# A change to a kernel

A Trainium2 kernel in Tile. Each change is traced through the code before it is run; then its result is given, and at the end why.

## The inputs

From the reference program:

~~~python
D_MODEL = 1024
BATCH = 1
SEQ = 256
DEPTH = 2
N_BRANCH = 4
BRANCH_W = D_MODEL // 4
POOL_WINDOWS = (2, 4, 8, 16)
POOL_GW = BRANCH_W // len(POOL_WINDOWS)
CONV_W = 3
DA_HEADS = 4
DA_HEAD_DIM = BRANCH_W // (2 * DA_HEADS)
DA_V_DIM = 2 * DA_HEAD_DIM
ROPE_THETA = 10000.0
Q_BLOCK = 128
SG_CHUNK = 128
SG_GROUPS = 4
SG_GW = BRANCH_W // SG_GROUPS
N_GROUPS = 4
EXPERTS_PER_GROUP = 4
N_EXPERTS = N_GROUPS * EXPERTS_PER_GROUP
TOP_K = 2
EXPERT_HIDDEN = 256
IN_COLS = BRANCH_W + 3 * BRANCH_W + 3 * BRANCH_W + 2 * BRANCH_W + N_BRANCH * D_MODEL
LN_EPS = 1e-5
NEG_INF = -1e30
DEEPNORM_ALPHA = (2 * DEPTH) ** 0.25
DEEPNORM_BETA = (8 * DEPTH) ** -0.25
kernel_name = 'hybrid_gated_pool_conv_diffattn_sgmlp_hmoe'
_drawn_inputs = setup_inputs
def setup_inputs(seed: int = 0) -> dict:
    key = jax.random.key(seed)
    ks = jax.random.split(key, 32)
    f32 = jnp.float32
    L = DEPTH
    def nrm(k, shape, scale):
        return jax.random.normal(k, shape, f32) * scale
    return {
        'x': nrm(ks[0], (BATCH, SEQ, D_MODEL), 1.0),
        'w_in': nrm(ks[1], (L, D_MODEL, IN_COLS), D_MODEL ** -0.5),
        'pool_w': nrm(ks[2], (L, len(POOL_WINDOWS), POOL_GW, POOL_GW), POOL_GW ** -0.5),
        'pool_scale': 1.0 + nrm(ks[3], (L, BRANCH_W), 0.02),
        'conv_w': nrm(ks[4], (L, CONV_W, BRANCH_W), CONV_W ** -0.5),
        'lam_q1': nrm(ks[5], (L, DA_HEAD_DIM), 0.1),
        'lam_k1': nrm(ks[6], (L, DA_HEAD_DIM), 0.1),
        'lam_q2': nrm(ks[7], (L, DA_HEAD_DIM), 0.1),
        'lam_k2': nrm(ks[8], (L, DA_HEAD_DIM), 0.1),
        'subln_g': 1.0 + nrm(ks[9], (L, DA_V_DIM), 0.02),
        'sg_ln_g': 1.0 + nrm(ks[10], (L, BRANCH_W), 0.02),
        'sg_ln_b': nrm(ks[11], (L, BRANCH_W), 0.02),
        'sg_w': nrm(ks[12], (L, SG_GROUPS, SG_CHUNK, SG_CHUNK), SG_CHUNK ** -0.5),
        'sg_b': 1.0 + nrm(ks[13], (L, SG_GROUPS, SG_CHUNK), 0.02),
        'w_branch': nrm(ks[14], (L, N_BRANCH, BRANCH_W, D_MODEL), BRANCH_W ** -0.5),
        'w_o': nrm(ks[15], (L, D_MODEL, D_MODEL), D_MODEL ** -0.5 * DEEPNORM_BETA),
        'ln1_g': 1.0 + nrm(ks[16], (L, D_MODEL), 0.02),
        'ln1_b': nrm(ks[17], (L, D_MODEL), 0.02),
        'w_rg': nrm(ks[18], (L, D_MODEL, N_GROUPS), D_MODEL ** -0.5),
        'b_rg': nrm(ks[19], (L, N_GROUPS), 0.01),
        'w_re': nrm(ks[20], (L, N_GROUPS, D_MODEL, EXPERTS_PER_GROUP), D_MODEL ** -0.5),
        'b_re': nrm(ks[21], (L, N_GROUPS, EXPERTS_PER_GROUP), 0.01),
        'w_gate': nrm(ks[22], (L, N_EXPERTS, D_MODEL, EXPERT_HIDDEN), D_MODEL ** -0.5),
        'w_up': nrm(ks[23], (L, N_EXPERTS, D_MODEL, EXPERT_HIDDEN), D_MODEL ** -0.5),
        'w_down': nrm(ks[24], (L, N_EXPERTS, EXPERT_HIDDEN, D_MODEL), EXPERT_HIDDEN ** -0.5 * DEEPNORM_BETA),
        'ln2_g': 1.0 + nrm(ks[25], (L, D_MODEL), 0.02),
        'ln2_b': nrm(ks[26], (L, D_MODEL), 0.02),
    }
def setup_inputs(seed=0):
    import zlib
    import numpy as np
    out = dict(_drawn_inputs(seed))
    spreads = {}
    factors = {'pool_scale': 8.0,
     'lam_q1': 3.562,
     'lam_k1': 3.184,
     'lam_q2': 3.397,
     'lam_k2': 6.155,
     'subln_g': 7.321,
     'sg_ln_g': 31.405,
     'sg_ln_b': 29.984,
     'sg_b': 21.436,
     'b_rg': 6.313,
     'b_re': 25.624}
    for name, (base, spread) in spreads.items():
        noise = np.random.default_rng([zlib.crc32(name.encode()), seed]).standard_normal(out[name].shape)
        drawn = base * np.exp(spread * noise) if base else spread * noise
        out[name] = __import__('jax').numpy.asarray(drawn.astype(out[name].dtype))
    for name, factor in factors.items():
        out[name] = (out[name] * factor).astype(out[name].dtype)
    return out
~~~

## The kernel

This version passes the check below. Parts that the changes do not touch are left out, as marked.

~~~python
import math
from contextlib import ExitStack, nullcontext
import numpy as np
import concourse.bass as bass
import concourse.tile as tile
from concourse import mybir
from concourse._compat import with_exitstack
F32 = mybir.dt.float32
F32R = mybir.dt.float32r
BF16 = mybir.dt.bfloat16
I32 = mybir.dt.int32
AF = mybir.ActivationFunctionType
OP = mybir.AluOpType
AX = mybir.AxisListType
L = 2
S = 256
D = 1024
P = 128
KD = D // P
ALPHA = (2 * L) ** 0.25
EPS = 1e-5
NU = 81
SCALE = 32 ** -0.5
# ... lines 24 to 29 stand in the diff
FIRST = CYCLE + 3
WARM = 10
FIRST_E = 33
C_COS, C_SIN, C_RC, C_IOTA, C_PERM, C_ID, C_REV, C_15 = 0, 256, 512, 544, 800, 928, 1056, 1060
C_N = 1076
W_PS, W_CW, W_SB, W_R, W_WS, W_PW, W_G1, W_B1 = 0, 2, 8, 12, 172, 684, 940, 948
W_N = 956
B_SUB, B_SG, B_SBB, B_R, B_LAM = 0, 256, 512, 768, 788
B_N = 916
def unit_names():
    n = [("p", c) for c in ("u", "vv", "v", "q", "k", "pool", "gb", "gc", "h")]
    for half in range(2):
        for bi, br in enumerate((0, 1, 3, 2)):
            n += [("t", br, half, 0), ("t", br, half, 1)]
            if bi % 2 == 0:
                n.append(("b", br, {0: 1, 3: 2}[br], half))
    n += [("o", kh, half) for kh in range(2) for half in range(2)]
    n += [("g", e, kh) if kh < 2 else ("d", e) for e in range(NE) for kh in range(3)]
    return n
@with_exitstack
def trunk(ctx: ExitStack, tc: tile.TileContext, x, xT, wu, rows, brow, lnp, cst, ut, out):
    nc = tc.nc
    V, A, G, T = nc.vector, nc.scalar, nc.gpsimd, nc.tensor
    dp = ctx.enter_context(tc.tile_pool(name="dp", bufs=1, space=bass.MemoryType.DRAM))
    x2d = dp.tile([P, 2, D], F32, name="x2d")
    cp = ctx.enter_context(tc.tile_pool(name="cp", bufs=1))
    raw_p = ctx.enter_context(tc.tile_pool(name="raw", bufs=RAW))
    sp_p = ctx.enter_context(tc.tile_pool(name="sp", bufs=SPL))
    mp = ctx.enter_context(tc.tile_pool(name="mp", bufs=1))
    big = ctx.enter_context(tc.tile_pool(name="big", bufs=1))
    sm = ctx.enter_context(tc.tile_pool(name="sm", bufs=2))
# ... lines 61 to 64 left out
    def nm(s):
        uid[0] += 1
        return f"{s}{uid[0]}"
    def f32(ap):
        return ap.bitcast(F32)
    def split(src, hi, lo, eng=V):
        A.copy(hi, src)
        eng.tensor_tensor(lo, src, f32(hi), op=OP.subtract)
    def psum():
        return ps_mm.tile([P, 512], F32, tag="mm", name=nm("mm"))
    def psumd():
        return ps_dn.tile([P, 512], F32, tag="dn", name=nm("dn"))
    def psum2():
        return [psumd(), psumd()]
    def psums():
        return ps_sm.tile([P, 512], F32, tag="sm", name=nm("ps"))
    class Unit:
        def __init__(self, l, i, pieces=1, raw=None):
            self.raw = raw if raw is not None else raw_p.tile([P, 2048], F32, tag="raw", name=nm("raw"))
            for q in range(pieces):
                c = slice(q * 2048 // pieces, (q + 1) * 2048 // pieces)
# ... lines 86 to 88 left out
        def quarter(self, q):
            if q % 2 == 0:
                hl = sp_p.tile([P, 2, 1024], F32R, tag="sp", name=nm("sp"))
                self.parts[q // 2] = (hl[:, 0], hl[:, 1])
            c = slice(q % 2 * 512, q % 2 * 512 + 512)
            split(self.raw[:, q * 512:(q + 1) * 512], *(h[:, c] for h in self.parts[q // 2]))
        def half(self, q, eng=None):
            if q not in self.parts:
                eng = eng or (G if q in self.pool else V)
                hl = sp_p.tile([P, 2, 1024], F32R, tag="sp", name=nm("sp"))
                hi, lo = hl[:, 0], hl[:, 1]
                split(self.raw[:, q * 1024:(q + 1) * 1024], hi, lo, eng)
# ... lines 101 to 106 left out
    def begin():
        xr = raw_p.tile([P, 2048], F32, tag="raw", name=nm("xr"))
        thi = big.tile([P, KD, S], F32R, tag="thi", name=nm("thi"))
        tlo = big.tile([P, KD, S], F32R, tag="tlo", name=nm("tlo"))
        u = Unit(0, 0, 0)
        for q in range(4):
            c = slice(q * 512, (q + 1) * 512)
            k = slice(q * 2, q * 2 + 2)
            nc.sync.dma_start(xr[:, c], xT[:, c])
            nc.sync.dma_start(u.raw[:, c], wu[0][:, c])
            split(xr[:, c].rearrange("p (k t) -> p k t", t=S), thi[:, k, :], tlo[:, k, :])
# ... lines 118 to 121 left out
    pw_ = psumd()
    for _ in range(WARM):
        T.matmul(pw_, warm[:, :P], warm, start=True, stop=True)
    u_, *first = begin()
    early = [u_, Unit(0, 1, 2), Unit(0, 2), Unit(0, 3)]
    cs = cp.tile([P, C_N], F32, name="cs")
    utb = cp.tile([P, 2, P], BF16, name="utb")
    with tc.issue_after(early[3].load.ins):
        nc.sync.dma_start(cs, cst)
        nc.sync.dma_start(utb, ut)
    oneb = cp.tile([P, P], BF16, name="oneb")
    G.memset(oneb, 1.0)
    onef = cp.tile([P, P], F32, name="onef")
    G.memset(onef, 1.0)
    cos = cs[:, C_COS:C_COS + 256]
    sin = cs[:, C_SIN:C_SIN + 256]
    rc = cs[:, C_RC:C_RC + 32].rearrange("p (j t) -> p j t", j=2)
    iota = cs[:, C_IOTA:C_IOTA + 256]
    ident = cs[:, C_ID:C_ID + 128]
    rev = cs[:, C_REV:C_REV + 4]
    down15 = cs[:, C_15:C_15 + 16]
    identb = cp.tile([P, P], BF16, name="identb")
    G.tensor_copy(identb, ident)
    maskb = utb[:, 1, :]
    idr = cp.tile([P, P], F32R, name="idr")
    G.tensor_copy(idr, ident)
    def rstd_of(var, n, tag):
        v = sm.tile([P, n], F32, tag=tag + "v", name=nm("v"))
        V.tensor_scalar(v, var, EPS, None, op0=OP.add)
        y = sm.tile([P, n], F32, tag=tag + "y", name=nm("y"))
        V.tensor_scalar(y.bitcast(I32), v.bitcast(I32), -0.5, 1597463007.0, op0=OP.mult, op1=OP.add)
        hv = sm.tile([P, n], F32, tag=tag + "hv", name=nm("hv"))
        V.tensor_scalar(hv, v, -0.5, None, op0=OP.mult)
        for _ in range(3):
            a = sm.tile([P, n], F32, tag=tag + "a", name=nm("a"))
# ... lines 157 to 161 left out
            y2 = sm.tile([P, n], F32, tag=tag + "y2", name=nm("y2"))
            V.scalar_tensor_tensor(y2, a, 1.5, y, op0=OP.add, op1=OP.mult)
            y = y2
        return y
    def three(ps, pairs, first=True, last=True):
        n = len(pairs) * 3
        i = 0
        for ah, al, bh, bl in pairs:
            for a, b in ((ah, bh), (al, bh), (ah, bl)):
                T.matmul(ps, a, b, start=(first and i == 0), stop=(last and i == n - 1))
                i += 1
    def stats(src, tag, w):
        st = sm.tile([P, len(src), 6], F32, tag=tag + "st", name=nm("st"))
        for i, s_ in enumerate(src):
            V.bn_stats(st[:, i, :], s_)
        mv = sm.tile([P, 2], F32, tag=tag + "mv", name=nm("mv"))
        V.bn_aggr(mv, st)
        return mv, rstd_of(mv[:, 1:2], 1, tag)
    def manual():
        return tc.manual_schedule(engines={mybir.EngineType.PE, mybir.EngineType.Activation, mybir.EngineType.DVE})
    HS = [slice(0, 512), slice(512, 1024)]
# ... lines 183 to 188 left out
    def tr4(src, t, half, ks=range(4)):
        tp = psums()
        for k in ks:
            T.transpose(tp[:, k * P:(k + 1) * P], src[:, t, (half * 4 + k) * P:(half * 4 + k + 1) * P], ident)
        return tp.rearrange("p (k c) -> p k c", k=4)[:, ks[0]:ks[-1] + 1, :]
    def row_to_channels(src, dst, t, half, ks=range(4)):
        A.copy(dst[:, half * 4 + ks[0]:half * 4 + ks[-1] + 1, t * P:(t + 1) * P], tr4(src, t, half, ks))
    def row_to_parts(src, hi, lo, t, half):
        d = (slice(None), slice(half * 4, half * 4 + 4), slice(t * P, (t + 1) * P))
        split(tr4(src, t, half), hi[d], lo[d])
    class Norm:
        def __init__(self, st, mv=None):
            t_ = lambda s_, w=1: sm.tile([P, w], F32, tag="ln" + s_, name=nm("n" + s_))
# ... lines 202 to 206 left out
            V.tensor_scalar(self.v, self.mv[:, 1:2], EPS, None, op0=OP.add)
            V.tensor_scalar(self.y.bitcast(I32), self.v.bitcast(I32), -0.5, 1597463007.0, op0=OP.mult, op1=OP.add)
# ... lines 209 to 211 left out
        def newton(self):
            V.scalar_tensor_tensor(self.a, self.y, self.hv[:, 0:1], self.y, op0=OP.mult, op1=OP.mult)
            V.scalar_tensor_tensor(self.y, self.a, 1.5, self.y, op0=OP.add, op1=OP.mult)
# ... lines 215 to 217 left out
        def offset(self):
            self.nmr = sm.tile([P, 1], F32, tag="lnnmr", name=nm("nmr"))
            V.tensor_tensor(self.nmr, self.nmu, self.y, op=OP.mult)
        def scale(self, xs, g, src):
            return V.scalar_tensor_tensor(xs, src, self.mv[:, 0:1], g, op0=OP.subtract, op1=OP.mult)
        def shift(self, xs, b):
            return V.scalar_tensor_tensor(xs, xs, self.y[:, 0:1], b, op0=OP.mult, op1=OP.add)
    class Router:
        def __init__(self, nrm, sw, lg, t):
            self.nrm, self.sw, self.lg, self.t = nrm, sw, lg, t
        def new(self, s_, shape, dt=F32):
            return sm.tile([P] + shape, dt, tag="r" + s_, name=nm("r" + s_))
        def first(self, s_, src, w):
# ... lines 231 to 234 left out
            V.tensor_tensor(c, src, m[:, :, None].to_broadcast([P, w, 4]), op=OP.is_equal)
# ... lines 236 to 315 left out
    def expert_act(ps, gate, si=None):
        si = si or act_tile()
# ... lines 318 to 320 left out
    def parts_of(ps, yy=None):
        yy = parts_tile() if yy is None else yy
        split(ps, yy[:, 0], yy[:, 1])
        return yy
    def tail(l, x_in, mhi, mlo, rw, wg, sw, unit, last):
        tks = [slice(0, P), slice(P, 2 * P)]
        x1 = big.tile([P, 2, D], F32, tag="xtok", name=nm("x1"))
        nc.sync.dma_start(x1, x_in)
        gb1 = load_norm(l, 0)
        rT = big.tile([P, KD, S], F32, tag="acc", name=nm("rT"))
# ... lines 331 to 341 left out
        at = {f_: i for i, f_ in enumerate(feed)}
# ... lines 343 to 355 left out
                        r = big.tile([P, 2048], F32, tag="acc", name=nm("w1"))
                    else:
                        r = None if (i if i < 8 else i - FIRST) % CYCLE in range(RAW) else sp_p.tile([P, 2048], F32, tag="sp", name=nm("wr"))
                    us.append(Unit(l, FIRST_E + 3 * feed[i][0] + feed[i][1], raw=r))
        two = []
# ... lines 361 to 364 left out
        def out_part(t, kh, half):
            three(po[t][half], [(mhi[:, 4 * kh + k, tks[t]], mlo[:, 4 * kh + k, tks[t]], *wo[kh, half][k]) for k in range(4)],
                  first=(kh == 0), last=(kh == 1))
# ... lines 368 to 373 left out
        def res(t, half, st, qs=(0, 1)):
            c = slice(half * 512 + qs[0] * 256, half * 512 + qs[-1] * 256 + 256)
            ps = po[t][half] if len(qs) == 2 else quarter[qs[0]]
# ... lines 377 to 379 left out
        def parts(t, half, n_):
            xs = x1[:, t, HS[half]]
# ... lines 382 to 396 left out
        def slots(t, e0, n):
            V.tensor_tensor(Q[t][:, e0:e0 + n, :], iota[:, None, :CAP].to_broadcast([P, n, CAP]),
                            rts[t].s16[:, e0:e0 + n, None].to_broadcast([P, n, CAP]), op=OP.is_equal)
        xg = [None, None]
        pgs = {}
        def gather(c, k, t):
            if xg[c] is None:
                xg[c] = mp.tile([P, KD, 512], F32, tag="T16b" if c == 0 else "T16a", name=nm("xg"))
            if t == 0:
                pgs[k] = psumd() if c or k in (4, 6) else psums() if k == 5 else psum()
# ... lines 407 to 409 left out
        def gathered(c, k):
            g_, b_ = rw[:, W_G1 + k:W_G1 + k + 1], rw[:, W_B1 + k:W_B1 + k + 1]
            if k % 2 == 0:
                A.activation(xg[c][:, k, :], pgs[k], AF.Identity, bias=b_, scale=g_)
            else:
                V.tensor_scalar(xg[c][:, k, :], pgs[k], g_, b_, op0=OP.mult, op1=OP.add)
        look(8)
        def keep_warm(q, n, ps):
            for _ in range(n):
                T.matmul(ps, idr, q[:, 0:8, :].rearrange("p e s -> p (e s)"), start=True, stop=True)
        with manual():
            st = [sm.tile([P, 4, 6], F32, tag=f"lnst{t}", name=nm("st")) for t in range(2)]
# ... lines 422 to 426 left out
            row_to_channels(x1, rT, 0, 0)
# ... lines 428 to 430 left out
            row_to_channels(x1, rT, 0, 1)
            lg0 = psumd()[:, :20]
# ... lines 433 to 436 left out
            logits(lg0, 0, range(KD))
# ... lines 438 to 445 left out
            row_to_channels(x1, rT, 1, 0)
# ... lines 447 to 449 left out
            lg1 = psumd()[:, :20]
            logits(lg1, 1, range(4))
            row_to_channels(x1, rT, 1, 1, range(0, 2))
            gather(0, 0, 0)
            res(1, 1, st[1], (1,))
            row_to_channels(x1, rT, 1, 1, range(2, 4))
# ... lines 456 to 472 left out
            for k in range(4):
                gather(0, k, 1)
                gathered(0, k)
            for k in range(4, 8):
                if k > 6:
                    gather(0, k, 0)
                gather(0, k, 1)
                gathered(0, k)
            slots(1, 8, 8)
# ... lines 482 to 489 stand in the diff
                for p_ in range(NP):
                    for t in range(2):
                        T.matmul(gp[:, p_, :], Q[t][:, 2 * p_:2 * p_ + 2, :].rearrange("p e s -> p (e s)"),
                                 rts[t].gh[:, 2 * p_:2 * p_ + 2, :].rearrange("p a b -> p (a b)"), start=(t == 0), stop=(t == 1))
                for j in range(2):
                    r = slice(j * CAP, (j + 1) * CAP)
                    V.tensor_reduce(gs[r, :], gp[r, :, 2 * j:2 * j + 2], axis=AX.X, op=OP.add)
            def counts():
                cn = psumd()[:, :16]
# ... lines 499 to 507 stand in the diff
                V.tensor_scalar(oh, key, top[:, i:i + 1], None, op0=OP.is_equal)
                for t in range(2):
                    sg = sm.tile([P, 2], F32, tag="osg", name=nm("osg"))
                    for j, v in enumerate((rts[t].s16, rts[t].g16)):
# ... lines 512 to 519 stand in the diff
                for j, w in enumerate((ww[:, 0:2048], ww[:, 2048:4096], wd)):
                    nc.sync.dma_start(w, wu[bass.ds(eu + j, 1)].rearrange("a p c -> p (a c)"))
            def gu(p, kh, ps):
                w = [raw(2 * p + j, kh) for j in range(2)]
                for k in range(4):
                    for j in range(2):
                        c = (p % 4) * P + j * CAP
                        T.matmul(ps[j * CAP:(j + 1) * CAP, :], xg[p // 4][:, 4 * kh + k, c:c + CAP],
                                 w[j][:, k * 512:(k + 1) * 512], start=(kh == 0 and k == 0), stop=(kh == 1 and k == 3))
            def down(p, aT, pd, halves=(0, 1)):
                w = [raw(2 * p + j, 2) for j in range(2)]
                for half in halves:
                    for k in range(2):
                        for j in range(2):
                            c = slice(j * CAP, (j + 1) * CAP)
                            T.matmul(pd[half][c, :], aT[:, k, c], w[j][:, k * 1024 + half * 512:k * 1024 + (half + 1) * 512],
                                     start=(k == 0), stop=(k == 1))
            def scatter(p, qt, yy, halves=(0, 1), ts=(0, 1)):
                for half in halves:
                    for t in ts:
                        for i in range(2):
                            T.matmul(acc[t][half], qt[:, tks[t]], yy[half][:, i], start=(p == 0 and i == 0), stop=(p == NP - 1 and i == 1))
            def residual_parts(t):
                hl = big.tile([P, 2, D], F32R, tag="acc", name=nm("hl"))
                A.mul(hl[:, 0], x1[:, t, :], ALPHA)
                V.scalar_tensor_tensor(hl[:, 1], x1[:, t, :], ALPHA, f32(hl[:, 0]), op0=OP.mult, op1=OP.subtract)
                return hl
            def residual_mm(t, hl):
                for half in range(2):
                    for i in range(2):
                        T.matmul(acc[t][half], idr, hl[:, i, HS[half]], start=False, stop=False)
            def start(p):
                ps = psums()
                gu(p, 0, ps)
                return ps
            def turn(p, si, todo=None, qt=None):
                tp = psums()
                for t in range(2):
                    T.transpose(tp[:, tks[t]], f32(Q[t][:, 2 * p:2 * p + 2, :].rearrange("p e s -> p (e s)")), ident)
                if todo:
                    scatter(*todo)
                for j in range(2):
                    T.transpose(tp[:, S + j * P:S + (j + 1) * P], si[:, j * P:(j + 1) * P], ident)
                aT = mp.tile([P, 2, P], F32, tag="aT", bufs=2, name=nm("aT"))
                A.copy(aT, tp[:, S:].rearrange("p (j q) -> p j q", j=2))
                qt = qt or slots_tile()
                A.copy(qt, tp[:, :S])
                return qt, aT
            def end(p, ps, si=None):
                gu(p, 1, ps)
                return expert_act(ps, gs[:, p:p + 1], si)
            def out_(p, qt, aT):
                pd = [psumd(), psumd()]
                down(p, aT, pd)
                return p, qt, [parts_of(pd[half]) for half in range(2)]
            ps = start(0)
            gu(0, 1, ps)
            slot_gates()
            si = expert_act(ps, gs[:, 0:1])
            counts()
            for t in range(2):
                for half in range(2):
                    xs = x1[:, t, HS[half]]
                    V.tensor_tensor(xs, xs, gb1[0][:, HS[half]], op=OP.mult)
                    V.tensor_tensor(xs, xs, gb1[1][:, HS[half]], op=OP.add)
            acc = None
            todo = None
            more = {1: (0, 1, 2, 3), 2: (4, 5, 6, 7)}
            def pair(p, si, todo, ps=None):
                ps = ps or start(p + 1)
                qt, aT = turn(p, si)
                if todo:
                    scatter(*todo)
                si = end(p + 1, ps)
                for k in more.get(p, ()):
                    for t in range(2):
                        gather(1, k, t)
                    gathered(1, k)
                return si, out_(p, qt, aT)
            si, todo = pair(0, si, None)
            acc = [[psum(), psum()] for _ in range(2)]
            for p in range(1, 4):
# ... lines 602 to 607 stand in the diff
            spare(0, CAP, fq, fg)
            ww = mp.tile([P, 4096], F32, tag="T16b", name=nm("ow"))
            wd = big.tile([P, 2048], F32, tag="thi", name=nm("od"))
        with tc.If(most > 16 * CAP + 15):
            fetch(0, ww, wd)
        with manual():
            hl = residual_parts(0)
            si, todo = pair(4, si, todo)
            residual_mm(0, hl)
            hl = residual_parts(1)
            si, todo = pair(5, si, todo)
            residual_mm(1, hl)
            gb2 = big.tile([P, 2, D], F32, tag="acc", name=nm("lnp"))
            nc.sync.dma_start(gb2, lnp[l, 2:4].partition_broadcast(P))
            ps = start(7)
            scatter(*todo)
        look(limit)
        qt, si7, yy = slots_tile(), act_tile(), [parts_tile() for _ in range(2)]
        def turn6():
            return turn(6, si, qt=qt)[1]
        def end6():
            end(7, ps, si7)
        def out6(aT, half):
# ... lines 631 to 649 stand in the diff
            if not last:
                nhi = big.tile([P, KD, S], F32R, tag="thi", name=nm("nhi"))
                nlo = big.tile([P, KD, S], F32R, tag="tlo", name=nm("nlo"))
            def split_next(n):
                for i in n if not last else ():
                    for q in range(2):
                        us[len(feed) + i].half(q, G)
            split_next((0, 1))
            if not last:
                keep_warm(Q[0], 18, psumd())
            st = [sm.tile([P, 2, 6], F32, tag=f"lnst{t}", name=nm("st")) for t in range(2)]
# ... lines 661 to 665 left out
            def scale(n_, t, half):
                n_.scale(y[:, t, HS[half]], gb2[:, 0, HS[half]], acc[t][half])
# ... lines 668 to 677 left out
            for half in range(2):
                V.bn_stats(st[0][:, half, :], acc[0][half])
            if last:
                sq = sm.tile([P, 6], F32, tag="sq", name=nm("sq"))
                mv = sq[:, 4:6]
                for half in range(2):
                    A.activation(y[:, 1, HS[half]], acc[1][half], AF.Identity, accum_out=sq[:, half:half + 1])
                n0 = Norm(st[0])
                nmu = sm.tile([P, 1], F32, tag="nmu2", name=nm("nmu"))
                V.tensor_scalar(nmu, sq[:, 0:1], sq[:, 1:2], -1.0 / D, op0=OP.add, op1=OP.mult)
                n0.newton()
                for half in range(2):
                    A.activation(y[:, 1, HS[half]], acc[1][half], AF.Square, bias=nmu, accum_out=sq[:, 2 + half:3 + half])
                scale(n0, 0, 0)
                for half in range(2):
                    ys = y[:, 1, HS[half]]
                    A.activation(ys, acc[1][half], AF.Identity, bias=nmu)
# ... lines 695 to 699 left out
                A.mul(ys, ys, n0.y)
                V.tensor_scalar(mv[:, 1:2], sq[:, 2:3], sq[:, 3:4], 1.0 / D, op0=OP.add, op1=OP.mult)
# ... lines 702 to 705 left out
                G.tensor_tensor(ys, ys, gb2[:, 1, HS[0]], op=OP.add)
# ... lines 707 to 712 left out
                done(1, 1)
            else:
                norm2(0)
                for half in range(2):
                    V.bn_stats(st[1][:, half, :], acc[1][half])
                    done(0, half)
                split_next((2, 3))
                norm2(1)
                for half in range(2):
# ... lines 722 to 798 stand in the diff
        def unit():
            i = nxt_u[0]
            nxt_u[0] += 1
            if i < len(early):
                return early[i]
            return Unit(l, i)
        lam_init = 0.8 - 0.6 * math.exp(-0.3 * l)
        tks = [slice(0, P), slice(P, 2 * P)]
        merged = big.tile([P, 2, D], F32, tag="acc", name=nm("acc"))
        mhi = mlo = None
        if True:
# ... lines 810 to 819 left out
            ps = {}
            for i, q, t in [(i, q, t) for i in range(2) for q in range(4) for t in range(2)] if l == 0 else \
                    [(i, q, t) for t in range(2) for i in range(2) for q in range(4)]:
                if q == 0:
                    ps[i, t] = psum()[:, :256]
                w = us[i].views(q // 2, 4)[q % 2 * 2:q % 2 * 2 + 2]
                three(ps[i, t], [(thi[:, 2 * q + k, tks[t]], tlo[:, 2 * q + k, tks[t]], *w[k]) for k in range(2)],
                      first=(q == 0), last=(q == 3))
                if q == 3:
                    A.activation(uv[:, t, i * 256:(i + 1) * 256], ps[i, t], AF.Gelu_apprx_tanh)
            u = unit()
            pv = [psum()[:, :256] for _ in range(2)]
            for q in range(2):
                for t in range(2):
                    three(pv[t], [(thi[:, 4 * q + k, tks[t]], tlo[:, 4 * q + k, tks[t]], *w) for k, w in enumerate(u.views(q, 4))],
                          first=(q == 0), last=(q == 1))
            for t in range(2):
                A.copy(vt[:, t, :], pv[t])
            wr = rw[:, W_R:W_R + 160].rearrange("p (k c) -> p k c", k=KD)
            wg = big.tile([P, KD, 40], F32, tag="wg", name=nm("wg"))
            V.tensor_tensor(wg[:, :, 0:20], wr, rw[:, W_G1:W_G1 + 8, None].to_broadcast([P, KD, 20]), op=OP.mult)
            V.tensor_tensor(wg[:, :, 20:40], wr, rw[:, W_B1:W_B1 + 8, None].to_broadcast([P, KD, 20]), op=OP.mult)
            wsum = sm.tile([P, 40], F32, tag="wsum", name=nm("wsum"))
            V.tensor_reduce(wsum, wg.rearrange("p k c -> p c k"), axis=AX.X, op=OP.add)
            pw = psums()[:, :40]
            T.matmul(pw, onef, wsum, start=True, stop=True)
            sw = sm.tile([P, 40], F32, tag="sw", name=nm("sw"))
            V.tensor_copy(sw[:, 0:20], pw[:, 0:20])
            V.tensor_tensor(sw[:, 20:40], pw[:, 20:40], bc[:, B_R:B_R + 20], op=OP.add)
            def proj_ch():
                u = unit()
                res = [psum()[:, :S] for _ in range(2)]
                for q in range(2):
                    for j in range(2):
                        c = slice(j * P, (j + 1) * P)
                        three(res[j], [(w[0][:, c], w[1][:, c], thi[:, 4 * q + k, :], tlo[:, 4 * q + k, :])
                                       for k, w in enumerate(u.views(q, 4))], first=(q == 0), last=(q == 1))
                return res
            yhl = mp.tile([P, 2, 4, 2, S], F32R, tag="T16b", name=nm("yhl"))
# ... lines 859 to 868 left out
            for name in ("q", "k"):
                res = proj_ch()
                src = mp.tile([P, 2, S], F32, tag="qk", bufs=2, name=nm("qk"))
                for j in range(2):
# ... lines 873 to 876 left out
                    V.tensor_tensor(src[:, j, :], src[:, j, :], tmp, op=OP.add)
                rot.append(src)
            qr, kr = rot
            A.mul(gsub, bc[:, B_SUB:B_SUB + 256], 1.0 - lam_init)
            def get_lam(after):
                pr = sm.tile([P, 2, 32], F32, tag="lam", name=nm("pr"))
# ... lines 883 to 885 left out
                ls = sm.tile([P, 2], F32, tag="ls", name=nm("ls"))
                V.tensor_reduce(ls, pr, axis=AX.X, op=OP.add)
                le = sm.tile([P, 2], F32, tag="le", name=nm("le"))
                with tc.issue_after(after.ins):
                    A.activation(le, ls, AF.Exp)
# ... lines 891 to 895 left out
            for t in range(2):
                nk = (t + 1) * P
                po = psums()[:, :256]
                for hp in range(2):
# ... lines 900 to 927 left out
                    tp = psums().rearrange("p (h k) -> p h k", h=2)[:, :, :nk]
# ... lines 929 to 931 left out
                    aT = mp.tile([P, 2, 256], F32, tag="aT", bufs=2, name=nm("aT"))[:, :, :nk]
# ... lines 933 to 947 left out
                tp = psums()
# ... lines 949 to 983 left out
            for j in range(2):
                A.copy(gbt[:, j, :], res[j])
            res = proj_ch()
            for j in range(2):
                A.copy(gct[:, j, :], res[j])
# ... lines 989 to 991 left out
            for j in range(2):
                V.tensor_tensor(z[:, j, 2:2 + S], res[j], gct[:, j, :], op=OP.mult)
            for j in range(2):
                w = [rw[:, W_CW + 3 * j + i:W_CW + 3 * j + i + 1] for i in range(3)]
                A.mul(gct[:, j, :], z[:, j, 0:S], w[0])
                for i in (1, 2):
                    V.scalar_tensor_tensor(gct[:, j, :], z[:, j, i:i + S], w[i], gct[:, j, :], op0=OP.mult, op1=OP.add)
            V.tensor_tensor(gct, gct, gbt, op=OP.mult)
            split(gct, yh[1], yl[1])
            wsm = rw[:, W_WS:W_WS + 512].rearrange("p (g t) -> p g t", g=4)
            G.affine_select(wsm, wsm, pattern=[[0, 4], [1, P]], base=0, channel_multiplier=-1,
                            compare_op=OP.is_ge, fill=0.0)
            for t in range(2):
# ... lines 1005 to 1007 left out
                V.scalar_tensor_tensor(vn, vv, mv[:, 0:1], bc[:, B_SG:B_SG + 256], op0=OP.subtract, op1=OP.mult)
                V.scalar_tensor_tensor(vn, vn, rs[:, 0:1], bc[:, B_SBB:B_SBB + 256], op0=OP.mult, op1=OP.add)
                pg = psums()[:, :256]
                yd = mp.tile([P, 256], F32, tag="yc", bufs=2, name=nm("yd"))
                for g in range(4):
                    c = slice(g * 64, (g + 1) * 64)
                    T.matmul(pg[:, c], wsm[:, g, :], vn[:, c], start=True, stop=True)
                for g in range(4):
                    c = slice(g * 64, (g + 1) * 64)
                    V.scalar_tensor_tensor(yd[:, c], pg[:, c], rw[:, W_SB + g:W_SB + g + 1], uv[:, t, c],
                                           op0=OP.add, op1=OP.mult)
                tp = psums()
                for j in range(2):
                    T.transpose(tp[:, j * P:(j + 1) * P], yd[:, j * P:(j + 1) * P], ident)
                split(tp[:, :256].rearrange("p (j q) -> p j q", j=2), yh[3][:, :, tks[t]], yl[3][:, :, tks[t]])
            for half in range(2):
                wb = None
                for bi, br in enumerate((0, 1, 3, 2)):
                    g_ = mp.tile([P, 2, 512], F32, tag="gate", bufs=2, name=nm("gate"))
                    pg = [psum(), psum()]
                    for kh in range(2):
                        u = unit()
                        for q in range(2):
                            k0 = kh * 4 + q * 2
                            for t in range(2):
                                three(pg[t], [(thi[:, k0 + k, tks[t]], tlo[:, k0 + k, tks[t]], *w) for k, w in enumerate(u.views(q, 2))],
                                      first=(k0 == 0), last=(k0 == 6))
                    for t in range(2):
                        A.activation(g_[:, t, :], pg[t], AF.Sigmoid)
# ... lines 1037 to 1039 left out
                    for t in range(2):
                        three(pb[t], [(yh[br][:, k, tks[t]], yl[br][:, k, tks[t]], *w) for k, w in enumerate(wb.views(bi % 2, 2))])
                    md = merged[:, :, HS[half]]
                    for t in range(2):
                        V.tensor_tensor(md[:, t, :] if bi == 0 else g_[:, t, :], pb[t], g_[:, t, :], op=OP.mult)
                    if bi > 0:
                        V.tensor_tensor(md, md, g_, op=OP.add)
                if half == 0:
                    mhl = mp.tile([P, 2, KD, S], F32R, tag="T16a", name=nm("mhl"))
                    mhi, mlo = mhl[:, 0], mhl[:, 1]
                for t in range(2):
                    tp = psums()
                    for k in range(4):
                        T.transpose(tp[:, k * P:(k + 1) * P], merged[:, t, (half * 4 + k) * P:(half * 4 + k + 1) * P], ident)
                    d = (slice(None), slice(half * 4, half * 4 + 4), tks[t])
                    split(tp.rearrange("p (k c) -> p k c", k=4), mhi[d], mlo[d])
            return tail(l, x_in, mhi, mlo, rw, wg, sw, unit, last)
    xt, (thi, tlo) = x, first
    for l in range(L):
        r = layer(l, xt, thi, tlo, l == L - 1, early)
        if r is not None:
            xt, thi, tlo, early = r
def constants():
    c = np.zeros((P, C_N), np.float32)
    half = 16
    inv = (np.float32(10000.0) ** (-np.arange(half, dtype=np.float32) / np.float32(half))).astype(np.float32)
    ang = (np.arange(S, dtype=np.float32)[:, None] * inv[None, :]).astype(np.float32)
    co = np.cos(ang.astype(np.float64)).astype(np.float32).T
    si = np.sin(ang.astype(np.float64)).astype(np.float32).T
    c[:, C_COS:C_COS + 256] = np.tile(co, (8, 1))
    c[:, C_SIN:C_SIN + 256] = np.tile(np.concatenate([-si, si], 0), (4, 1))
    i = np.arange(P)
    t = np.arange(S)
    for j in range(2):
        for q in range(2):
            w = (2, 4, 8, 16)[2 * j + q]
            c[q * 64:(q + 1) * 64, C_RC + 16 * j:C_RC + 16 * (j + 1)] = (
                np.float32(1.0) / np.minimum(t[:16] + 1, w).astype(np.float32))
    c[:, C_IOTA:C_IOTA + 256] = np.arange(1, 257)
    for p in range(P):
        b, r = divmod(p, 32)
        c[b * 32 + (r + 16) % 32, C_PERM + p] = 1.0
    c[:, C_ID:C_ID + 128] = np.eye(P)
    c[:, C_REV:C_REV + 4] = [4, 3, 2, 1]
    c[:, C_15:C_15 + 16] = 15 - np.arange(16)
    u = np.zeros((P, 2, P), np.float32)
    u[:, 0] = i[:, None] < i[None, :]
    u[:, 1] = np.where(i[:, None] >= i[None, :], 0.0, -1e30)
    import ml_dtypes
    u = u.astype(ml_dtypes.bfloat16)
    return c, u
COLS = {"pool": 0, "gb": 256, "gc": 512, "h": 768, "q": 1024, "k": 1280, "v": 1536, "u": 1792, "vv": 2048}
def kernel(**inputs):
    import concourse.bacc as bacc
    from concourse.bass_utils import run_bass_kernel_spmd
    I = {k: np.asarray(v) for k, v in inputs.items()}
    f = np.float32
# ... lines 1097 to 1099 left out
    units = np.empty((L * NU, P, 2048), f)
    for l in range(L):
        for i, n in enumerate(unit_names()):
# ... lines 1103 to 1107 left out
            elif n[0] == "b":
                units[l * NU + i] = np.concatenate(
# ... lines 1110 to 1114 left out
            elif n[0] == "g":
                r = slice(n[2] * 512, (n[2] + 1) * 512)
                w = np.concatenate([I["w_gate"][l, n[1]][r], I["w_up"][l, n[1]][r]], axis=1)
# ... lines 1118 to 1120 left out
    rows = np.zeros((L, P, W_N), f)
    brow = np.zeros((L, B_N), f)
    lnp = np.zeros((L, 4, D), f)
    for l in range(L):
# ... lines 1125 to 1130 left out
        wr = np.concatenate([I["w_rg"][l], I["w_re"][l].transpose(1, 0, 2).reshape(D, 16)], axis=1)
        rows[l, :, W_R:W_R + 160] = wr.reshape(KD, P, 20).transpose(1, 0, 2).reshape(P, 160)
        rows[l, :, W_G1:W_G1 + 8] = I["ln1_g"][l].reshape(KD, P).T
        rows[l, :, W_B1:W_B1 + 8] = I["ln1_b"][l].reshape(KD, P).T
        rows[l, :, W_WS:W_WS + 512] = I["sg_w"][l].transpose(2, 0, 1).reshape(P, 512)
        brow[l, B_SUB:B_SUB + 256] = np.tile(I["subln_g"][l], 4)
# ... lines 1137 to 1146 left out
    arrs = {
        "x": x.reshape(2, P, D).transpose(1, 0, 2),
        "xT": x.T.reshape(KD, P, S).transpose(1, 0, 2).reshape(P, 2048),
# ... lines 1150 to 1153 left out
    for name, a in arrs.items():
        a = np.ascontiguousarray(a)
        arrays[f"in_{name}_dram"] = a
        args.append(nc.dram_tensor(f"in_{name}_dram", a.shape, mybir.dt.from_np(a.dtype), kind="ExternalInput").ap())
    args.append(nc.dram_tensor("out_0_dram", (S, D), F32, kind="ExternalOutput").ap())
# ... lines 1159 to 1161 left out
    return r.results[0]["out_0_dram"].reshape(1, S, D)
~~~

## The check

Each version is built for the chip and then run in the instruction-level simulator with its race detector on. The run must end, and the outputs must be finite and agree with the reference within bounds. A version can fail by a data race, a semaphore race, a deadlock, NaN or inf, wrong values, a read of memory that it has not written, or a refusal by the build. The simulator fills memory that was never written with NaN and refuses most reads of bytes that still belong to an earlier tile. Tile gives a tile its slot at its first write; tiles of one tag take their slots in the order in which the code first writes them, while other ready work may be reordered; a deadlock over slots is found when the kernel is built.

## Change 1, to the kernel above

~~~diff
--- before.py
+++ after.py
@@ -24,6 +24,7 @@
 RAW = 4
 SPL = 8
 CAP = 64
+MORE = 32
 NE = 16
 NP = NE // 2
 CYCLE = RAW + SPL
@@ -482,8 +483,8 @@
             finish(r0.gate(), r1.gate())
             gs = sm.tile([P, NP], F32, tag="gs", name=nm("gs"))
             key = sm.tile([P, 16], F32, tag="key", name=nm("key"))
-            top = sm.tile([P, 8], F32, tag="top", name=nm("top"))
-            topi = sm.tile([P, 8], I32, tag="topi", name=nm("topi"))
+            top = sm.tile([P, 9], F32, tag="top", name=nm("top"))
+            topi = sm.tile([P, 9], I32, tag="topi", name=nm("topi"))
             ei = sm.tile([P, 8], I32, tag="ei", name=nm("ei"))
             def slot_gates():
                 gp = psumd()[:, :NE * 2].rearrange("p (a b) -> p a b", b=4)
@@ -499,9 +500,10 @@
                 for t in range(2):
                     T.matmul(cn, oneb, rts[t].sel, start=(t == 0), stop=(t == 1))
                 V.scalar_tensor_tensor(key, cn, 16.0, down15, op0=OP.mult, op1=OP.add)
-                V.max(top, key)
+                V.max(top[:, 0:8], key)
+                V.scalar_tensor_tensor(top[:, 8:9], top[:, 0:1], -16.0 * MORE, top[:, 1:2], op0=OP.add, op1=OP.max)
                 V.tensor_copy(topi, top)
-                V.tensor_scalar(ei, topi, 15, None, op0=OP.bitwise_and)
+                V.tensor_scalar(ei, topi[:, 0:8], 15, None, op0=OP.bitwise_and)
                 V.tensor_scalar(ei, ei, -3, 45 + l * NU + FIRST_E, op0=OP.mult, op1=OP.add)
             def spare(i, base, q, gt):
                 oh = sm.tile([P, 16], F32, tag="oh", name=nm("oh"))
@@ -512,8 +514,8 @@
                         m = sm.tile([P, 16], F32, tag="om", name=nm("om"))
                         V.tensor_tensor(m, v, oh, op=OP.mult)
                         V.tensor_reduce(sg[:, 0:1] if j == 0 else gt[:, t:t + 1], m, axis=AX.X, op=OP.add)
-                    V.tensor_scalar(q[t].rearrange("p (j s) -> p j s", j=2),
-                                    iota[:, None, base:base + CAP].to_broadcast([P, 2, CAP]), sg[:, 0:1], None, op0=OP.is_equal)
+                    V.tensor_scalar(q[t].rearrange("p (j s) -> p j s", j=4),
+                                    iota[:, None, base:base + MORE].to_broadcast([P, 4, MORE]), sg[:, 0:1], None, op0=OP.is_equal)
             def fetch(i, ww, wd):
                 eu = nc.values_load(ei[0:1, i:i + 1], engines=(mybir.EngineType.SP,), min_val=l * NU + FIRST_E,
                                     max_val=l * NU + FIRST_E + 45)
@@ -602,6 +604,7 @@
                 si, todo = pair(p, si, todo)
                 if p == 1:
                     most = nc.values_load(topi[0:1, 0:1], min_val=0, max_val=16 * S + 15)
+                    rest = nc.values_load(topi[0:1, 8:9], min_val=-16 * MORE, max_val=16 * S + 15)
             oo = big.tile([P, 1040], F32, tag="tlo", name=nm("oo"))
             fq = [oo[:, 768 + t * P:768 + (t + 1) * P] for t in range(2)]
             fg = oo[:, 1024:1026]
@@ -631,19 +634,21 @@
             pd = {half: psumd()}
             down(6, aT, pd, (half,))
             parts_of(pd[half], yy[half])
-        overflow(topi, most, spare, fetch, ww, wd, oo, fq, fg, x1, acc, (turn6, end6, out6))
         todo, si = (6, qt, yy), si7
+        overflow(topi, (most, rest), spare, fetch, ww, wd, oo, fq, fg, x1, acc,
+                 (turn6, end6, out6, lambda: scatter(*todo, (0, 1), (0,))))
         with manual():
             if last:
                 A.activation(gs[:, 0:1], gs[:, 0:1], AF.Square)
-            qt, aT = turn(7, si, (*todo, (0, 1), (0,)))
+            qt, aT = turn(7, si)
+            scatter(*todo, (0,), (1,))
             pd = [psumd(), psumd()]
             down(7, aT, pd)
             yl_ = big.tile([P, 2, 2, 512], F32R, tag="xtok", name=nm("yl"))
             yy = []
             for half in range(2):
                 yy.append(parts_of(pd[half], yl_[:, half]))
-            scatter(*todo, (0, 1), (1,))
+            scatter(*todo, (1,), (1,))
             for t in range(2):
                 scatter(7, qt, yy, (0, 1), (t,))
             y = mp.tile([P, 2, D], F32, tag="T16a", name=nm("y"))
@@ -722,77 +727,95 @@
                     done(1, half)
                 nc.sync.dma_start(x2d, y)
         return None if last else (x2d, nhi, nlo, us[len(feed):])
-    def overflow(topi, k0, spare, fetch, ww, wd, oo, q, gt, x1, acc, pair):
+    def overflow(topi, counts, spare, fetch, ww, wd, oo, q, gt, x1, acc, pair):
         tks = [slice(0, P), slice(P, 2 * P)]
-        xs = oo[:, 0:512].rearrange("p (k s) -> p k s", k=KD)
-        si = oo[:, 512:640]
-        aT = oo[:, 640:768]
-        yo = sp_p.tile([P, 2, 512], F32R, tag="sp", name=nm("yo"))
+        rows4 = [slice(j * MORE, (j + 1) * MORE) for j in range(4)]
+        xs = oo[:, 0:256].rearrange("p (k s) -> p k s", k=KD)
+        xt = oo[:, 256:512]
+        su = oo[:, 512:576]
+        si = oo[:, 576:704]
+        aT = oo[:, 704:768].rearrange("p (k s) -> p k s", k=2)
+        yo = sp_p.tile([P, 2, 256], F32R, tag="sp", name=nm("yo"))
         qt = slots_tile()
         def chunk(i, base, pair=None):
             if i or base > CAP:
                 fetch(i, ww, wd)
                 spare(i, base, q, gt)
-            pg = psumd()
-            for k in range(KD):
-                for t in range(2):
-                    T.matmul(pg[:, k * CAP:(k + 1) * CAP], x1[:, t, k * P:(k + 1) * P], q[t][:, :CAP], start=(t == 0), stop=(t == 1))
-            A.copy(xs, pg.rearrange("p (k s) -> p k s", k=KD))
+            pg = psumd()[:, :256]
+            for t in range(2):
+                for j in range(4):
+                    T.matmul(pg[rows4[j], :], q[t][:, :MORE], x1[:, t, j * 256:(j + 1) * 256], start=(t == 0), stop=(t == 1))
+            A.copy(xt, pg)
             if pair:
                 at = pair[0]()
+            tp = psumd()[:, :S]
+            for t in range(2):
+                T.transpose(tp[:, tks[t]], q[t], ident)
+            V.tensor_copy(qt, tp)
+            tp = psumd()[:, :S]
+            for h in range(2):
+                T.transpose(tp[:, tks[h]], xt[:, tks[h]], ident)
+            A.copy(xs.rearrange("p (j h) s -> p h j s", h=2), tp.rearrange("p (h j s) -> p h j s", h=2, j=4))
+            if pair:
+                pair[2](at, 0)
             gp = psumd()[:, :1]
             for t in range(2):
                 T.matmul(gp, q[t], gt[:, t:t + 1], start=(t == 0), stop=(t == 1))
             g_ = sm.tile([P, 1], F32, tag="og", name=nm("og"))
             V.tensor_copy(g_, gp)
-            tp = psumd()[:, :S]
-            for t in range(2):
-                T.transpose(tp[:, tks[t]], q[t], ident)
-            V.tensor_copy(qt, tp)
-            ps = psumd()
-            wv = ww.rearrange("p (k g j c) -> p k j g c", k=KD, g=2, j=2)
+            ps = psumd()[:, :P].rearrange("p (g c) -> p g c", g=2)
+            wv = ww.rearrange("p (k g j c) -> p k j g c", k=KD, g=2, j=4)
             for k in range(KD):
-                for j in range(2):
-                    T.matmul(ps[j * CAP:(j + 1) * CAP, 0:256].rearrange("p (g c) -> p g c", g=2), xs[:, k, :], wv[:, k, j],
-                             start=(k == 0), stop=(k == KD - 1))
-            A.activation(si, ps[:, 0:P], AF.Silu)
-            V.scalar_tensor_tensor(si, ps[:, P:2 * P], g_[:, 0:1], si, op0=OP.mult, op1=OP.mult)
+                for j in range(4):
+                    T.matmul(ps[rows4[j]], xs[:, k, :], wv[:, k, j], start=(k == 0), stop=(k == KD - 1))
+            A.activation(su, ps[:, 0, :], AF.Silu)
+            V.scalar_tensor_tensor(si.rearrange("p (b c) -> p b c", b=2), ps[:, 1:2, :].to_broadcast([P, 2, 64]), g_[:, 0:1],
+                                   su[:, None, :].to_broadcast([P, 2, 64]), op0=OP.mult, op1=OP.mult)
             if pair:
-                pair[2](at, 0)
+                pair[2](at, 1)
             tp = psumd()[:, :P]
             T.transpose(tp, si, ident)
-            A.copy(aT, tp)
-            if pair:
-                pair[2](at, 1)
-            pd = psumd()
-            for k in range(2):
-                for j in range(2):
-                    T.matmul(pd[j * CAP:(j + 1) * CAP, :], aT[:, k * CAP:(k + 1) * CAP], wd[:, k * 1024 + j * 512:k * 1024 + (j + 1) * 512],
-                             start=(k == 0), stop=(k == 1))
-            yy = parts_of(pd, yo)
+            for b in range(2):
+                r = slice(b * 64, b * 64 + 64)
+                A.copy(aT[r], tp[r].rearrange("p (k b s) -> p b k s", k=2, b=2)[:, b])
             if pair:
                 pair[1]()
+            pd = psumd()[:, :256]
+            for k in range(2):
+                for j in range(4):
+                    T.matmul(pd[rows4[j], :], aT[:, k, :], wd[:, k * 1024 + j * 256:k * 1024 + (j + 1) * 256],
+                             start=(k == 0), stop=(k == 1))
+            split(pd, yo[:, 0], yo[:, 1])
+            if pair:
+                pair[3]()
             for t in range(2):
-                for half in range(2):
-                    r = slice(half * CAP, (half + 1) * CAP)
+                for j in range(4):
                     for i_ in range(2):
-                        T.matmul(acc[t][half], qt[r, tks[t]], yy[r, i_], start=False, stop=False)
+                        T.matmul(acc[t][j // 2][:, j % 2 * 256:j % 2 * 256 + 256], qt[rows4[j], tks[t]], yo[rows4[j], i_],
+                                 start=False, stop=False)
         def past(base, i):
-            k_ = nc.values_load(topi[0:1, i:i + 1], min_val=0, max_val=16 * S + 15) if i or base > CAP else k0
-            first = i == 0 and base == CAP
-            with tc.If(k_ > 16 * base + 15) as c:
-                with manual():
-                    chunk(i, base, pair if first else None)
-                if i == 0 and base + CAP < S:
-                    past(base + CAP, 0)
-                if i + 1 < 2 * S // (base + 1):
-                    past(base, i + 1)
-            if first:
+            if base == CAP and i == 0:
+                with tc.If(counts[0] > 16 * CAP + 15) as c:
+                    with manual():
+                        chunk(0, CAP, pair)
+                    with tc.If(counts[1] > 16 * CAP + 15):
+                        past(CAP + MORE, 0)
+                        past(CAP, 1)
                 with c.Else(), manual():
                     at = pair[0]()
                     pair[1]()
                     for half in range(2):
                         pair[2](at, half)
+                    pair[3]()
+                return
+            k_ = nc.values_load(topi[0:1, i:i + 1], min_val=0, max_val=16 * S + 15)
+            with tc.If(k_ > 16 * base + 15):
+                with manual():
+                    chunk(i, base)
+                if i == 0 and base + MORE < S:
+                    past(base + MORE, 0)
+                if i + 1 < 2 * S // (base + 1):
+                    past(base, i + 1)
         past(CAP, 0)
     def layer(l, x_in, thi, tlo, last, early):
         nxt_u = [0]
~~~

### Trace

1. The diff in order.
 - `MORE = 32` is added beside `CAP = 64`.
 - `top` and `topi` grow from 8 to 9 columns (pool `sm`).
 - `counts` writes `top[:, 8:9]` and narrows `ei`'s source to `topi[:, 0:8]`.
 - `spare` fills `q[t]` as 4 copies of 32 slots instead of 2 of 64.
 - A second register `rest` is loaded from `topi[0:1, 8:9]`.
 - `todo, si = (6, qt, yy), si7` moves above the `overflow` call. A fourth callback scatters pair 6 for `t=0`, and the later turn and scatters are re-split.
 - `overflow` is rewritten: `oo` is re-cut, `yo` is 256 wide, there are four column tiles of 32, and a 32-row scatter goes into `acc`.
 - `past` is restructured with a nested `If` on `rest`.

2. `top`, column 8. `V.max(top[:, 0:8], key)` writes eight columns. The next Vector instruction writes column 8 as max(top0 - 512, top1), and `V.tensor_copy(topi, top)` then reads nine written columns. The test `counts[1] > 1039` holds when top0 > 1551 = 16*96+15, or top1 > 1039. Those are the conditions of `past(96, 0)` and `past(64, 1)`. Since top1 >= 0, the value is never negative, so it is within the declared bounds. Closed by the `scalar_tensor_tensor` line.

3. Slots. `iota[:, None, base:base + MORE]` for base 64 selects slots 65..96. The bases run 64, 96, ..., 224; at 224 the test `base + MORE < S` is 256 < 256, false, so column 256 is never passed. Is the rank-1 expert at base 96 reached? `past(96, 0)` calls `past(96, 1)`, because 1 < 512//97 = 5. Closed.

4. The cuts of `oo` are xs 0:256, xt 256:512, su 512:576, si 576:704, aT 704:768, q 768:1024 and gt 1024:1026. They are disjoint and end inside 1040. Closed.

5. Gather. `pg[rows4[j], :]` takes `q[t][:, :32]` (K=128, M=32) against 256 columns of `x1`. Four open groups share one bank. The Trainium skill's PSUM page says `first_mm` clears only the bank in the quadrants written, and each j has its own quadrant, so t=1 still accumulates. Row 32j+s of `xt` holds columns 256j..256j+255. Transposing half h gives block k = 2j+h, and the `(j h)` rearrangement puts it there. Index check closed.

6. Gate and up. `wv` has k=8, g=2, j=4, c=64, which makes 4096. `ps[rows4[j]]` is [32, 2, 64] and matches `wv[:, k, j]`. `su` is written from `ps[:, 0, :]` before the Vector instruction reads it. That instruction has one PSUM input, `ps[:, 1:2, :]`, and `su` in SBUF. `si` holds two copies of the 64 columns. After the transpose, partition 64b+c, column 32j+s holds hidden 64j+c. `aT[r]` takes j = 2k+b, hence hidden 128k+64b+c, as `wd` wants. Closed.

7. Down. `pd[rows4[j], :]` again has one quadrant per group; `split` writes `yo[:, 0]` and `yo[:, 1]` before the scatter reads them. Closed.

8. Scatter into `acc`: `T.matmul(acc[t][j // 2][:, ...], qt[rows4[j], tks[t]], yo[rows4[j], i_], ...)`. For t=0:
 - j=0, K rows 0:32, bank acc[0][0], columns 0:256.
 - j=1, K rows 32:64, the same bank, columns 256:512.
 - j=2 and j=3 do the same with acc[0][1].
 The old code sent rows 0:64 to `acc[t][0]` and rows 64:128 to `acc[t][1]`, which are different banks. Does anything separate j=0 from j=1? Both are TensorE instructions, issued back to back, with no wait printed. The Trainium skill's PSUM page says that TensorE writes from different row tiles of one tiling mode into one bank × quadrant collide even at disjoint columns, and that software must synchronise them. The output spans all four quadrants, so the banks and quadrants coincide. This is a real hazard in the taken `If` branch. It stays open as a possible bank conflict.

9. The moved assignment. Before, `overflow(...)` ran and then `todo, si = (6, qt, yy), si7`. Now the assignment comes first. Who reads `si`? The callback is
 `def turn6(): return turn(6, si, qt=qt)[1]`
 It takes `si` from the enclosing `tail` at call time, not at definition time. `overflow` calls it as `at = pair[0]()`, in `chunk` and again in `c.Else()`. Does it still see pair 6's activation, returned by `pair(5, si, todo)`?
 At the call, `si` is bound to `si7`, so the read is of another tile.

10. Who writes `si7`? It comes from `act_tile()` in `qt, si7, yy = slots_tile(), act_tile(), ...`, which writes nothing in the printed lines. The only printed writer is `end6`, through `end(7, ps, si7)` and `expert_act(ps, gs[:, 7:8], si7)`.
 - `If` branch: `pair[0]()`, then `pair[2](at, 0)`, `pair[2](at, 1)`, then `pair[1]()`. The write comes after the read.
 - `Else` branch: `at = pair[0]()`, then `pair[1]()`. The write is again after the read.
 Inside `turn`, `T.transpose(tp[:, S + j * P:...], si[:, j * P:(j + 1) * P], ident)` reads 128 columns of `si7` for j=0 and 1. Under `manual()` the PE order follows the code, and the dependency tracker has no earlier writer to attach. The body of `act_tile` is left out, but even if its slot held an old activation, the bytes would be another tile's.

11. Could the name be saved elsewhere? `turn6` has no default argument for `si`, and `pair[0]()` passes none. `qt` is still pair 6's tile, because the rebinding `qt, aT = turn(7, si)` comes after `overflow`. `todo` in the new lambda needs the moved assignment and gets (6, qt, yy); `yy` is written by both `out6` calls before `pair[3]()` in either branch. So only `si` is wrong. After `overflow`, `turn(7, si)` reads `si7`, by then written, as intended.

12. Remaining places. The scatters of pair 6 cover t=0 in the callback, then t=1 half 0 and t=1 half 1. Each (half, t) occurs once. In `If`/`Else`, the `Else` directly follows its `If`, with the nested `If` closed inside the first. Both closed.

13. Ranking. Step 9's read happens in layer 0, in both branches, on every schedule, and precedes the scatter of step 8. Step 8 needs the overflow branch and a detector that sees row tiles. The forecast is therefore a read of a tile, `si7`, that nothing has yet written.

Verdict before the run: it reads memory that it has not written, or goes out of bounds (chance of passing: 3 in 100).

### Result

The version failed with a data race.

~~~text
PsumBankConflict: PSUM bank conflict (core 0): PE WRITE(mm1261_8320) and the earlier PE WRITE(mm1261_8320) both use PSUM bank 2, partitions 0-31, and nothing orders them: the earlier instruction is PE instruction #3217 and engine PE is only synchronized with PE instructions through #3211. PSUM collision: two Tensor Engine matmuls from different row tiles (stationary operands at SBUF partitions 0 and 32, tiling mode 32x128) write the same PSUM bank quadrant (partitions 0-127 and 0-127) without ordering. The PE array runs different row tiles of one tiling mode concurrently; on trn2 this is NRT error 1004 (PSUM_COLLISION) at 4 or more fp32 columns per matmul and silently wrong sums at 1-2 columns.
Prior Instruction I-8907 :  PE Matmult wait:S[DVE_49]>=1156 out=[dt.float32@mm1261_8320_set:[[512, 128], [1, 256]]] in=[dt.float32r@yo1362_8792_set+256:[[512, 32], [1, 256]], dt.float32r@QT1363_8793_set:[[256, 32], [1, 128]]] start_tensor_calc=False stop_tensor_calc=False tile_size=(32, 128) tile_position=(0, 0) 
Current Instruction I-8908 :  PE Matmult out=[dt.float32@mm1261_8320_set+256:[[512, 128], [1, 256]]] in=[dt.float32r@yo1362_8792_set+16384:[[512, 32], [1, 256]], dt.float32r@QT1363_8793_set+8192:[[256, 32], [1, 128]]] start_tensor_calc=False stop_tensor_calc=False tile_size=(32, 128) tile_position=(32, 0) 
~~~

## Trying a fix

Step 8 found it: I-8907 and I-8908 are its j=0 and j=1 at `tile_position` (0, 0) and (32, 0), both in `mm1261`, bank 2. One K=128 matmul per bank, over masked `yo`, removes the row tiles. Step 9's late-bound `si`, which this message does not show, is bound too.

~~~diff
--- before.py
+++ after.py
@@ -627,5 +627,5 @@
         look(limit)
         qt, si7, yy = slots_tile(), act_tile(), [parts_tile() for _ in range(2)]
-        def turn6():
+        def turn6(si=si):
             return turn(6, si, qt=qt)[1]
         def end6():
@@ -736,5 +736,6 @@
         si = oo[:, 576:704]
         aT = oo[:, 704:768].rearrange("p (k s) -> p k s", k=2)
-        yo = sp_p.tile([P, 2, 256], F32R, tag="sp", name=nm("yo"))
+        mk = oo[:, 1026:1030]
+        yo = sp_p.tile([P, 2, D], F32R, tag="sp", name=nm("yo"))
         qt = slots_tile()
         def chunk(i, base, pair=None):
@@ -786,12 +787,15 @@
                     T.matmul(pd[rows4[j], :], aT[:, k, :], wd[:, k * 1024 + j * 256:k * 1024 + (j + 1) * 256],
                              start=(k == 0), stop=(k == 1))
-            split(pd, yo[:, 0], yo[:, 1])
+            V.tensor_reduce(mk, ident.rearrange("p (j s) -> p j s", j=4), axis=AX.X, op=OP.add)
+            for j in range(4):
+                c = slice(j * 256, (j + 1) * 256)
+                A.mul(yo[:, 0, c], pd, mk[:, j:j + 1])
+                V.scalar_tensor_tensor(yo[:, 1, c], pd, mk[:, j:j + 1], f32(yo[:, 0, c]), op0=OP.mult, op1=OP.subtract)
             if pair:
                 pair[3]()
             for t in range(2):
-                for j in range(4):
+                for half in range(2):
                     for i_ in range(2):
-                        T.matmul(acc[t][j // 2][:, j % 2 * 256:j % 2 * 256 + 256], qt[rows4[j], tks[t]], yo[rows4[j], i_],
-                                 start=False, stop=False)
+                        T.matmul(acc[t][half], qt[:, tks[t]], yo[:, i_, HS[half]], start=False, stop=False)
         def past(base, i):
             if base == CAP and i == 0:
~~~

Every scatter now spans all 128 rows, and the mask leaves only row block j in column block j, so the sums are unchanged. `yo` grows to 2048 words, the size other `sp` tiles already have, with its first write at the same place. The mask uses spare columns 1026:1030 of `oo`. `turn6` keeps pair 6's activation. The main risk is a later fault that the stop hid, such as slot order around the moved callbacks. Chance of passing: 80 in 100.

The patched version passed the check.

The run confirms that the patched lines pass the check; the patched version was not run on a chip. The patch cures the conflict: no scatter in `chunk` uses 32-row tiles any longer. It recomputes the mask in each chunk. "One K=128 matmul per bank" is false: `for i_ in range(2)` issues two. The `si=si` hunk was not tested alone, so it is not proven.

## Why change 1 failed

The deciding rule is in the message and in the Trainium skill's PSUM page: two row tiles of one tiling mode may not write one bank × quadrant unordered, disjoint columns or not. The version before the change sent its two 64-row halves to different banks, `acc[t][0]` and `acc[t][1]`. A chip would be harmed: at 256 columns the page and the message both give error 1004.

The trace in hindsight. Step 8 left the conflict "open as a possible bank conflict", although its own facts (K rows 0:32 and 32:64, same bank, no wait, the page's rule) already settled it whenever the branch runs. Step 13 is where the forecast went wrong. It demoted the conflict because it "needs the overflow branch and a detector that sees row tiles", while the check names a race detector, and it assumed without evidence that the `si7` read would be reported first.

The late binding in step 9 is sound: `turn6` reads `si` when called. The patched version binds pair 6's activation with `si=si` at the definition, so it does not have that fault. No run shows its effect alone, and the message does not explain why it was not reported earlier. Step 10 claimed too much in saying that the bytes "would be another tile's", since the body of `act_tile` is not printed.

To carry over. When a change cuts a matmul's contraction rows into smaller tiles, list for each pair of matmuls that nothing orders the row tile and the PSUM bank × quadrants: writes from different row tiles of one tiling mode into one bank × quadrant need ordering even at disjoint columns.
